# A change to a kernel

A Trainium2 kernel in raw Bass. Each change is traced through the code before it is run; then its result is given, and at the end why.

## The inputs

From the reference program:

~~~python
D_MODEL = 1024
BATCH = 1
SEQ = 256
DEPTH = 2
CHUNK = 64
HG_HEADS = 4
HG_DK = 128
HG_W = HG_HEADS * HG_DK
RET_HEADS = 4
RET_DK = 128
RET_DV = 256
RET_QK = RET_HEADS * RET_DK
RET_V = RET_HEADS * RET_DV
ML_HEADS = 4
ML_DK = 128
ML_DV = 256
ML_QK = ML_HEADS * ML_DK
ML_V = ML_HEADS * ML_DV
CONV_W = 4
D_FF = 4 * D_MODEL
EPS = 1e-6
GATE_CAP = 15.0
ROPE_BASE = 10000.0
N_EVEN = (DEPTH + 1) // 2
N_ODD = DEPTH // 2
EVEN_IN = 4 * HG_W + 2 * RET_QK + 2 * RET_V
EVEN_OUT = HG_W + RET_V
ODD_IN = 2 * ML_QK + 2 * ML_V + 2 * ML_HEADS
DEPTH_2 = 1
N_HEADS = 8
HEAD_DIM = 128
ATTN_WIDTH = N_HEADS * HEAD_DIM
CONV_WIDTH = 1024
CONV_K = 3
MOBA_BLOCK = 256
MOBA_TOPK = 3
Q_CHUNK = 8
N_BUCKETS = 32
MAX_DISTANCE = 128
IN_WIDTHS = (ATTN_WIDTH, ATTN_WIDTH, ATTN_WIDTH, ATTN_WIDTH,
             CONV_WIDTH, CONV_WIDTH, CONV_WIDTH, CONV_WIDTH,
             D_MODEL, D_MODEL)
IN_COLS = sum(IN_WIDTHS)
IN_OFFSETS = tuple(int(o) for o in np.cumsum(IN_WIDTHS)[:-1])
def setup_inputs(seed=0):
    out = dict(first_inputs(seed))
    for name, value in second_inputs(seed + 1).items():
        if name != "x":
            out[name + "_2"] = value
    return out
def setup_inputs(seed=0):
    import zlib
    import numpy as np
    out = dict(_drawn_inputs(seed))
    spreads = {}
    factors = {'hg_lower_bound': 2.934,
     'od_conv_b': 7.458,
     'norm_g_2': 8.0,
     'rel_bias_2': 64.0,
     'w_o_attn_2': 3.774}
    for name, (base, spread) in spreads.items():
        noise = np.random.default_rng([zlib.crc32(name.encode()), seed]).standard_normal(out[name].shape)
        drawn = base * np.exp(spread * noise) if base else spread * noise
        out[name] = __import__('jax').numpy.asarray(drawn.astype(out[name].dtype))
    for name, factor in factors.items():
        out[name] = (out[name] * factor).astype(out[name].dtype)
    return out
~~~

## The kernel

This version passes the check below. Parts that the changes do not touch are left out, as marked.

~~~python
from contextlib import ExitStack
import numpy as np
import concourse.bass as bass
from concourse import mybir
F32 = mybir.dt.float32
F32R = mybir.dt.float32r
U8 = mybir.dt.uint8
ALU = mybir.AluOpType
ACT = mybir.ActivationFunctionType
AX_X = mybir.AxisListType.X
P = 128
D = 1024
SEQ = 256
# ... lines 14 to 17 left out
DK = 128
# ... lines 19 to 29 left out
T_COS, T_SIN = 0, 256
T_RET = 512
T_RESET = 1536
T_CAUSAL = 1792
T_UPPER = 2048
T_IDENT = 2176
T_ONEHOT = 2304
T_MASKS = 2560
T_END = 3584
LEVELS = (64, 32, 16, 8, 4, 2, 1)
R_NORM = 0
R_LOWER = 64
R_HG, R_RET = 76, 77
R_CONVW, R_CONVB = 79, 111
R_ML = 119
ROWS1 = 121
R2_C, R2_NORM, R2_BADA, R2_CONVW = 0, 8, 16, 40
ROWS2 = 64
def shape_tables():
    f32 = np.float32
    tbl = np.zeros((P, T_END), f32)
    half = P // 2
    inv = (f32(10000.0) ** (-np.arange(half, dtype=f32) / f32(half))).astype(f32)
    ang = (np.arange(SEQ, dtype=f32)[:, None] * inv[None, :]).astype(f32)
# ... lines 54 to 61 stand in the diff
        log_g = np.log1p(-np.exp2(-5.0 - h))
        dec = np.where(t >= s, np.exp(log_g * np.maximum(t - s, 0.0)), 0.0)
        tbl[:, T_RET + h * SEQ:T_RET + (h + 1) * SEQ] = dec * float(DK) ** -0.5
    tbl[:, T_RESET:T_RESET + SEQ] = (np.arange(SEQ) % CHUNK != 0)[None, :]
    tbl[:, T_CAUSAL:T_CAUSAL + SEQ] = np.where(t >= s, 0.0, MASKED)
    tbl[:, T_UPPER:T_UPPER + P] = t[:, :P] >= s
    tbl[:, T_IDENT:T_IDENT + P] = np.eye(P)
    n = np.arange(SEQ)
    large = 16 + (np.log(np.maximum(n, 1).astype(f32) / f32(16)) / f32(np.log(8.0)) * f32(16)).astype(np.int32)
    bucket = np.where(n < 16, n, np.minimum(large, 31))
    tbl[:32, T_ONEHOT:T_ONEHOT + SEQ] = np.arange(32)[:, None] == bucket[None, :]
    masks = np.zeros((P, len(LEVELS) + 1, P), f32)
    i = np.arange(P)
    for n_level, m in enumerate(LEVELS):
        same = (i[:, None] // (2 * m)) == (i[None, :] // (2 * m))
        masks[:, n_level] = same & (i[:, None] % (2 * m) < m) & (i[None, :] % (2 * m) >= m)
    masks[:, len(LEVELS)] = np.eye(P)
    tbl[:, T_MASKS:T_END] = masks.reshape(P, -1)
    return tbl
QK_ORDER = (0, 2, 1, 3)
def weight_units():
    us = []
    def cols(w, c0, n, role):
        us.extend(("F", w, 0, c0 + UCOLS * i, role, i) for i in range(n // UCOLS))
    def wide(w, c0, n, role, first=0):
# ... lines 87 to 91 left out
    wide("ev_w_in", 1024, 512, "hi")
    cols("ev_w_in", 2048, 512, "rq")
    cols("ev_w_in", 2560, 512, "rk")
# ... lines 95 to 111 left out
        for role, c0 in (("cc", 5120), ("cx", 6144), ("cb", 4096), ("cg", 7168)):
# ... lines 113 to 119 left out
def mlp(us, layer):
    for j in range(9):
# ... lines 122 to 125 left out
        elif j < 8:
# ... lines 127 to 130 left out
UNITS = weight_units()
NU = len(UNITS)
SLABS = {"F": KT, "C": KT, "T": 4, "B": 2}
EVAC = {"hf": "act", "hq": "act", "hi": "act", "rq": "dve", "rk": "dve", "rv": "act", "hgate": "act",
# ... lines 135 to 139 left out
for _u, (_kind, _, _, _, _role, _i) in enumerate(UNITS):
# ... lines 141 to 147 left out
    elif _kind == "T":
# ... lines 149 to 162 left out
def at(role, i=0):
    return next(u for u, it in enumerate(UNITS) if it[4] == role and it[5] == i)
def last_of(role):
    return max(u for u, it in enumerate(UNITS) if it[4] == role)
# ... lines 167 to 179 left out
for _u in range(-AHEAD, NU):
    for _s in splits_at(_u):
        _by = "ada" if UNITS[_s][0] == "C" else "dve"
# ... lines 183 to 187 left out
def build(nc, a, out):
    ctx = ExitStack()
    with ctx:
        cursor = [(nc.sbuf_base + 63) // 64 * 64]
        def place(name, shape, dt, at_byte=None):
            size = int(np.prod(shape[1:])) * (1 if dt == U8 else 4)
# ... lines 194 to 196 left out
            return nc.alloc_sbuf_tensor_at(name, list(shape), dt, offset=at_byte)
# ... lines 198 to 207 left out
        scr2 = place("scr2", (P, 4, 512), F32, y_at + 12288 + 4096)
# ... lines 209 to 228 left out
        lbs = place("lbs", (P, 4, HEADS), F32)
        gz = place("gz", (P, 2, 8), F32)
        gzb = place("gzb", (P, 8), F32)
        gcap = place("gcap", (P, 2, 8), F32)
        glf = place("glf", (P, 2, 4), F32)
        gB = place("gB", (P, 2, 4), F32)
        gg = place("gg", (P, 2, 4), F32)
        gm = place("gm", (P, 2, 4), F32)
        gden = place("gden", (P, 2, 4), F32)
        gdi = place("gdi", (P, 2, 4), F32)
        gc = place("gc", (P, TT, HEADS), F32)
        gs = place("gs", (P, KT), F32)
        mx = place("mx", (P, 2, 2), F32)
        sm = place("sm", (P, 2, 2), F32)
        assert cursor[0] <= nc.sbuf_usable_end, (cursor[0], nc.sbuf_usable_end)
        PS = [ctx.enter_context(nc.psum_tensor(f"bank{i}", [P, 512], F32)) for i in range(8)]
        scratch_dram = nc.dram_tensor("bias_scratch", (ATT_HEADS, 384), F32, kind="Internal").ap()
        gate_dram = nc.dram_tensor("gate_scratch", (1, D), F32, kind="Internal").ap()
        names = (
            "raw0 raw1 raw2 raw3 hi lo_dve used evac_act evac_dve "
            "d_x0 d_x1 d_rows d_small d_tables d_causal d_wg d_u d_bias d_out d_grow d_gate "
# ... lines 250 to 256 stand in the diff
        ).split()
        S = {n: ctx.enter_context(nc.semaphore("s_" + n)) for n in names}
        raw_sem = [S["raw0"], S["raw1"], S["raw2"], S["raw3"]]
        block = ctx.enter_context(nc.Block())
        wf = work[:, :, :].rearrange("p k t -> p (k t)")
        ar = arena[:, :]
        def view(lo, *dims):
            v = ar[:, lo:lo + int(np.prod(dims))]
            if len(dims) == 1:
                return v
            if len(dims) == 2:
                return v.rearrange("p (a b) -> p a b", a=dims[0])
            return v.rearrange("p (a b c) -> p a b c", a=dims[0], b=dims[1])
        rows1, rows2 = ar[:, 10240:10368], ar[:, 10368:10496]
        rel_in, onehot = ar[0:32, 10496:10504], ar[0:32, 10512:10768]
        u_row = ar[0:ATT_HEADS, 10768:11152]
        g_qk = view(0, HEADS, 2, SEQ)
        g_b = view(2048, HEADS * SEQ)
        g_v = view(3072, TT, 512)
        g_gate = view(4096, TT, 512)
        r_qk = view(5120, HEADS, 2, SEQ)
# ... lines 278 to 282 left out
        cosT, sinT = tables[:, 0:SEQ], tables[:, SEQ:2 * SEQ]
        ret_dec = tables[:, T_RET:T_RET + HEADS * SEQ].rearrange("p (h t) -> p h t", h=HEADS)
        reset = tables[:, T_RESET:T_RESET + SEQ]
        m_qk = view(0, 2 * HEADS, SEQ)
        m_v = view(2048, TT, D)
        m_og = view(4096, TT, D)
        m_raw = view(4096, 4, 2, SEQ)
        m_w = view(6144, HEADS, 384)
        m_s = view(7680, HEADS, 384)
        m_junk = view(9216, HEADS, TT, SEQ)
        causal, upper = tables[:, 0:SEQ], tables[:, SEQ:SEQ + P]
        gT, MT = wf[0:HEADS, 0:SEQ], wf[0:HEADS, SEQ:2 * SEQ]
        a_q, a_k = view(0, KT, SEQ), view(2048, KT, SEQ)
        a_v, a_g = view(4096, TT, D), view(6144, KT, SEQ)
        c_y = view(8192, KT, SEQ)
        c_u, c_t = view(10240, 512), view(10752, 512)
        merged, o_mc = view(0, TT, D), view(2048, TT, D)
        y_conv = view(8192, TT, D)
        fin_t, fin_gain, fin_gate = view(0, TT, D), view(4096, D), view(5120, D)
        fin_p, fin_junk = view(6144, TT, D), view(8192, TT, D)
        yg, junk_x, junk_y, grow = view(0, TT, D), view(2048, TT, D), view(6144, 4, 512), view(8192, D)
        h_shift = view(9216, KT, SEQ)
        work_t = wf.rearrange("p (t d) -> p t d", t=TT)
# ... lines 306 to 312 stand in the diff
            return [j for j in range(len(items)) if ITEM_UNITS[j] == u]
        def decays_to(i):
            return sum(lv != 7 for _, lv in items[:i + 1])
        def x_bank(k):
            return PS[4 + k // 2][:, (k % 2) * SEQ:(k % 2 + 1) * SEQ]
        def x_half(t, k):
            return PS[2 + 2 * t + k // 4][:, (k % 4) * P:(k % 4 + 1) * P]
        def h_count(n, t, k):
            return KT + 2 * KT * (n - 1) + KT * t + k + 1
        def x_count(n, t, half):
            return 4 * (n - 1) + 2 * t + half + 1
        def tokens(t):
            return slice(t * P, (t + 1) * P)
        LATE = (1, 2, 3)
        x_row = {1: view(10240, SEQ), 2: tables[:, 384:384 + SEQ], 3: view(10240, SEQ)}
        def x_rms(n):
            return x_row[n].unsqueeze(1).broadcast_to([P, 2, SEQ])
        def a_unit(h):
            return at("cc") - 1 + (3 * h) // 2
        def acc(t, half):
            return PS[4 + 2 * t + half]
        def r_bank(t, h):
# ... lines 335 to 337 left out
        def m_bank(t, half):
            return PS[(2, 3, 0, 1)[2 * t + half]]
        def half_of(half):
            return slice(512 * half, 512 * (half + 1))
        def y_pairs_before(p):
            return sum(PHASE_KT[q] // 2 for q in range(p))
        def y_source(p, i):
            return view({4: 8192, 5: 6144}[p] + 512 * i, 512)
        def turned(p, j):
            return PS[TURN_BANK[p][j]][:, :], TURNS[p][j]
        def turn_count(p, j):
            return {0: 0, 2: len(TURNS[0])}[p] + j + 1
        def hidden_turned(i):
            return PS[(2, 4)[i]][:, :]
        def turn_gain(p, j):
            c = R_HG if TURNS[p][j][0] >= 8 else (R_RET if p == 0 else R_ML) + TURNS[p][j][0] % 2
            return col1[:, c:c + 1]
        def blocks_of(x, blocks):
            a0, a1 = blocks
            return x[:, a0:a1 + 1:a1 - a0, :]
        def wait_acc(eng, p, t, half):
            if (t, half) == (1, 1):
# ... lines 360 to 365 stand in the diff
            eng.wait_ge(S["evac_act"] if EVAC[UNITS[u][4]] == "act" else S["evac_dve"], EVAC_AT[u, t])
        def wait_bank(eng, u, b):
            if BEFORE[u, b] is not None:
                wait_evac(eng, *BEFORE[u, b])
        def wait_used(eng, u):
            eng.wait_ge(S["used"], u + 1)
        def split_by(u):
            return LOW_OF[u][0]
        def wait_low(eng, u):
            eng.wait_ge(S["lo_" + LOW_OF[u][0]], LOW_OF[u][1])
        def unit_src(u):
            kind, w, r0, c0, _, _ = UNITS[u]
            n, cols = P * SLABS[kind], UELEMS // SLABS[kind]
            return a[w][r0:r0 + n, c0:c0 + cols].rearrange("(k p) c -> p k c", p=P)
        def part(t, u):
            if u in OWN and t is not raw:
                if u == OWN[0]:
                    return (hh if t is wh else hl)[:, :, :].rearrange("p k t -> p (k t)")
                return (wh_end if t is wh else wl_end)[:, :]
            return t[:, u % RING, :]
        def slot(t, u):
            return part(t, u).rearrange("p (k c) -> p k c", k=SLABS[UNITS[u][0]])
        def wait_home(eng, u):
# ... lines 389 to 393 left out
            elif u >= RING:
# ... lines 395 to 398 left out
        def _(eng):
            eng.dma_start(x[:, 0, :], a["x"][0:P, :]).then_inc(S["d_x0"], 16)
            eng.dma_start(ident[:, :], a["tbl"][:, T_IDENT:T_IDENT + P]).then_inc(S["d_rows"], 16)
            eng.dma_start(x[:, 1, :], a["x"][P:2 * P, :]).then_inc(S["d_x1"], 16)
            eng.dma_start(rows1[0:ROWS1, :], a["rows1"]).then_inc(S["d_rows"], 16)
            for u in range(NU):
                if u == 1:
                    eng.dma_start(rows2[0:ROWS2, :], a["rows2"]).then_inc(S["d_small"], 16)
                    eng.dma_start(rel_in, a["rel_bias"]).then_inc(S["d_small"], 16)
                    eng.dma_start(onehot, a["tbl"][0:32, T_ONEHOT:T_ONEHOT + SEQ]).then_inc(S["d_small"], 16)
                    eng.dma_start(g_lf, a["tbl"][:, T_MASKS:T_END]).then_inc(S["d_masks"], 16)
                if u == RING:
                    eng.dma_start(tables[:, :], a["tbl"][:, 0:T_CAUSAL]).then_inc(S["d_tables"], 16)
                    eng.dma_start(wg[:, :, :],
                                  a["od_w_in"][:, 3072:3080].rearrange("(k p) c -> p k c", p=P)).then_inc(S["d_wg"], 16)
                    eng.dma_start(gzb[:, :], a["gate_b"].broadcast_to([P, 8])).then_inc(S["d_wg"], 16)
                if u == at("mv"):
                    eng.wait_ge(S["y_ret"], 2)
                    eng.dma_start(tables[:, 0:384], a["tbl"][:, T_CAUSAL:T_CAUSAL + 384]).then_inc(S["d_causal"], 16)
                for n, (v, i) in enumerate((("up0", 3), ("up0", 8), ("up1", 3), ("up1", 8))):
                    if u == at(v, i):
                        if n % 2 == 0:
                            eng.wait_ge(S["yl_turn"], turn_count(n, len(TURNS[n]) - 1))
# ... lines 422 to 430 left out
                if u == at("out5"):
                    eng.wait_ge(S["aout"], ATT_HEADS)
                    eng.wait_ge(S["d_gate"], 16)
                    eng.dma_start(fin_gate, gate_dram.broadcast_to([P, D])).then_inc(S["d_gain"], 16)
                    eng.dma_start(fin_gain, a["final_gain"].broadcast_to([P, D])).then_inc(S["d_gain"], 16)
# ... lines 436 to 445 left out
            for t in range(TT):
                for half, done in enumerate((S["fin_act"], S["fin_dve"])):
# ... lines 448 to 452 left out
        def _(eng):
            def mm(o, l, r, start, stop):
                return eng.matmul(o, l, r, start=start, stop=stop, skip_group_check=True)
            def a_first(u):
                def both(w, h, k, first=False, last=False):
                    for g in range(2):
                        m = mm(bank(u)[:, g * SEQ:(g + 1) * SEQ], w[:, k, g * P:(g + 1) * P], h[:, k, :], first and g == 0, last)
                    return m
                for k in range(KT):
                    eng.wait_ge(S["hh"], k + 1)
                    both(slot(wh, u), hh, k, first=k == 0)
                for k in range(KT):
                    eng.wait_ge(S["hl"], k + 1)
                    both(slot(wh, u), hl, k)
                wait_low(eng, u)
                for k in range(KT):
                    m = both(slot(wl, u), hh, k, last=k == KT - 1)
                m.then_inc(S["used"], 1)
            def t_first(u, n):
                if n not in LATE:
                    x_turn(n, 0)
                for t in range(TT):
                    dst = PS[t][:, :]
                    wait_bank(eng, u, t)
                    for k in range(KT):
                        v = u + k // 4
                        if t == 0 and k % 4 == 0:
                            eng.wait_ge(S["hi"], SPLIT_OF[v] + 1)
                            wait_low(eng, v)
                        eng.wait_ge(S["hh"], h_count(n, t, k))
                        mm(dst, hh[:, k, tokens(t)], slot(wh, v)[:, k % 4, :], k == 0, False)
                        mm(dst, hh[:, k, tokens(t)], slot(wl, v)[:, k % 4, :], False, False)
                    for k in range(KT):
# ... lines 486 to 489 left out
                        m = mm(dst, hl[:, k, tokens(t)], slot(wh, v)[:, k % 4, :], False, k == KT - 1)
# ... lines 491 to 495 left out
            def hidden_turn(layer):
                eng.wait_ge(S["sq"], 16 * layer + 2)
# ... lines 498 to 503 left out
            def f_low_last(u):
                w_hi, w_lo, o = slot(wh, u), slot(wl, u), bank(u)
                wait_bank(eng, u, BANK_OF[u])
                for g in range(2):
                    for k in range(KT):
                        c, dst = slice(g * P, (g + 1) * P), o[:, g * SEQ:(g + 1) * SEQ]
                        mm(dst, w_hi[:, k, c], hh[:, k, :], (g, k) == (0, 0), False)
                        mm(dst, w_hi[:, k, c], hl[:, k, :], False, False)
# ... lines 512 to 516 left out
            def f_forward(u):
                w_hi, w_lo, o = slot(wh, u), slot(wl, u), bank(u)
                wait_bank(eng, u, BANK_OF[u])
                for g in range(2):
                    for k in range(KT):
                        c, dst = slice(g * P, (g + 1) * P), o[:, g * SEQ:(g + 1) * SEQ]
                        mm(dst, w_hi[:, k, c], hh[:, k, :], k == 0, False)
                        mm(dst, w_hi[:, k, c], hl[:, k, :], False, False)
                        m = mm(dst, w_lo[:, k, c], hh[:, k, :], False, k == KT - 1)
                m.then_inc(S["used"], 1)
            def t_forward(u):
                k0 = 4 * (UNITS[u][5] % 2)
                w_hi, w_lo = slot(wh, u), slot(wl, u)
                for t in range(TT):
                    if k0 == 0:
                        wait_bank(eng, u, t)
                    c, dst = slice(t * P, (t + 1) * P), PS[t][:, :]
                    for k in range(4):
                        mm(dst, hh[:, k0 + k, c], w_hi[:, k, :], k0 + k == 0, False)
                        mm(dst, hh[:, k0 + k, c], w_lo[:, k, :], False, False)
                        m = mm(dst, hl[:, k0 + k, c], w_hi[:, k, :], False, k0 + k == KT - 1)
# ... lines 538 to 540 left out
            def mod_sums(u):
                i = UNITS[u][5]
# ... lines 543 to 546 left out
            def b_part(u, t, half, first, last):
                role, i = UNITS[u][4:]
# ... lines 549 to 556 left out
            def b_forward(u):
                i = UNITS[u][5]
# ... lines 559 to 565 left out
            def b_end(u):
                for t in range(TT):
                    for half in range(2):
                        if PHASE[UNITS[u][4]] == 5 and (t, half) == (1, 1):
# ... lines 570 to 584 left out
            def b_last():
                first = at("out6")
                for t in range(TT):
                    eng.wait_ge(S["yl6"], 2 * t + 2)
                    for half in range(2):
                        for u in range(first, NU):
                            if (t, half) == (0, 0):
                                eng.wait_ge(S["hi"], SPLIT_OF[u] + 1)
# ... lines 593 to 600 left out
            def spread(dst, col):
                return mm(dst, col.broadcast_to([P, P]), ident[:, :], True, True)
# ... lines 603 to 631 left out
            def level_scores(i):
                half, lv = items[i]
                dst = PS[2 + i % 2]
# ... lines 635 to 638 left out
                for h in range(2):
                    for tt in range(TT):
# ... lines 641 to 644 left out
                        if lv == 8:
                            if tt == 0:
                                m = mm(dst[:, h * P:(h + 1) * P], kk[:, 0:P], qq[:, P:2 * P], True, True)
                        else:
                            c = slice(tt * P, (tt + 1) * P)
                            m = mm(dst[:, (2 * h + tt) * P:(2 * h + tt + 1) * P], kk[:, c], qq[:, c], True, True)
                m.then_inc(S["smm"], 1)
            def gated_out():
                eng.wait_ge(S["pred"], len(items))
                for t in range(TT):
                    for h in range(HEADS):
                        dst, d = PS[2 + t][:, h * DK:(h + 1) * DK], slice(h * DK, (h + 1) * DK)
                        if t == 0:
                            m = mm(dst, wf[:, (2 * h) * P:(2 * h + 1) * P], g_v[:, 0, d], True, True)
                        else:
                            mm(dst, wf[:, 1024 + h * P:1024 + (h + 1) * P], g_v[:, 0, d], True, False)
                            m = mm(dst, wf[:, (2 * h + 1) * P:(2 * h + 2) * P], g_v[:, 1, d], False, True)
                    m.then_inc(S["hout"], 1)
            def ret_scores():
                eng.wait_ge(S["rope"], 4)
                for h in range(HEADS):
                    rq, rk = r_qk[:, h, 0, :], r_qk[:, h, 1, :]
                    mm(PS[4 + h][:, 0:SEQ], rk[:, 0:P], rq, True, True)
                    m = mm(PS[4 + h][:, SEQ:SEQ + P], rk[:, P:2 * P], rq[:, P:2 * P], True, True)
                m.then_inc(S["rmm"], 1)
            def values_out(dst, t, v, h, probs):
                d = slice(h * RET_DV, (h + 1) * RET_DV)
                if t == 0:
                    return mm(dst, probs[:, 0:P], v[:, 0, d], True, True)
                mm(dst, probs[:, P:2 * P], v[:, 0, d], True, False)
                return mm(dst, probs[:, 2 * P:3 * P], v[:, 1, d], False, True)
            def turn(p, j):
                bank_j, blocks = turned(p, j)
                hg = blocks[0] >= 8
                eng.wait_ge(S["y_hg"] if hg else S["y_ret"] if p == 0 else S["y_ml"], 1 if hg else j // 2 + 1)
                src = m_og if p == 2 else g_gate if hg else r_gate
                for n, b in enumerate(blocks):
# ... lines 682 to 685 left out
                m.then_inc(S["turn"], 1)
# ... lines 687 to 694 left out
            def gate_cumsum():
# ... lines 696 to 699 left out
                mm(o[:, 36:40], ones[:, 0:1].broadcast_to([P, P]), glf[:, 0, :], True, False)
# ... lines 701 to 706 left out
            def gate_max():
                eng.wait_ge(S["M"], 1)
                for h in range(HEADS):
                    m = mm(PS[5 + h // 2][:, (h % 2) * SEQ:(h % 2 + 1) * SEQ],
                           ident[0:HEADS, h:h + 1].broadcast_to([HEADS, P]), MT, True, True)
# ... lines 712 to 757 left out
            for u in range(NU):
                kind, _, _, _, role, i = UNITS[u]
# ... lines 760 to 763 left out
                if kind != "C":
                    eng.wait_ge(S["hi"], SPLIT_OF[u] + 1)
# ... lines 766 to 769 left out
                elif u in LOW_LAST:
                    f_low_last(u)
                elif u in GROUP_AT:
                    t_first(u, GROUP_AT[u])
                elif u == at("hf"):
                    a_first(u)
                elif kind == "F":
                    f_forward(u)
                elif kind == "T":
                    t_forward(u)
                elif kind == "C":
                    mod_sums(u)
                else:
# ... lines 783 to 785 left out
                    elif p in (0, 2):
                        eng.wait_ge(S["yl_turn"], turn_count(p, TURNS_FOR[p][i] - 1))
# ... lines 788 to 795 left out
                    elif u + 1 not in ENDS:
# ... lines 797 to 803 left out
                if u == at("rgate"):
                    wait_evac(eng, last_of("rv"), 1)
                    eng.wait_ge(S["rdec"], HEADS)
                    for h in range(HEADS):
                        for t in range(TT):
                            m = values_out(r_bank(t, h), t, r_v, h, r_p[:, h, :])
                        m.then_inc(S["rout"], 1)
                if u == at("rgate", 2):
                    gated_out()
                if u == at("hgate"):
                    for j in range(4):
                        turn(0, j)
                if u == at("out0", 1):
                    turn(0, 4)
                    turn(0, 5)
# ... lines 819 to 831 left out
                if u == at("mog", 2):
                    turn(2, 0)
                    turn(2, 1)
                if u == at("out2"):
                    turn(2, 2)
                    turn(2, 3)
# ... lines 838 to 845 left out
        def _(eng):
            steps = [0]
            def link(ins):
                steps[0] += 1
                ins.then_inc(S["step_dve"], 1)
                eng.wait_ge(S["step_dve"], steps[0])
            def tt(o, x, y, op):
                return eng.tensor_tensor(o, x, y, op)
# ... lines 854 to 857 left out
            def split(u):
                eng.wait_ge(raw_sem[u % RING], 16 * (u // RING + 1))
                eng.wait_ge(S["hi"], SPLIT_OF[u] + 1)
# ... lines 861 to 863 left out
            def mod_rows(u):
# ... lines 865 to 867 left out
                w, o = slot(raw, u), mod_part(UNITS[u][5])
                link(ts(o, w[:, 0, :], cf[:, 0:1], None, ALU.mult))
                for k in range(1, KT - 1):
                    link(stt(o, w[:, k, :], cf[:, k:k + 1], o, ALU.mult, ALU.add))
                stt(o, w[:, KT - 1, :], cf[:, KT - 1:KT], o, ALU.mult, ALU.add).then_inc(S["lo_ada"], 1)
# ... lines 873 to 880 left out
            def prenorm_first():
                for t in range(TT):
                    link(x_root(0, t))
# ... lines 884 to 895 left out
            def x_new(p, t, last_gain):
                eng.wait_ge(S["ysd"], 2 * p + t + 1)
                link(last_gain)
                link(eng.reciprocal(rs[:, 2 + t:3 + t], sd[:, 2 + t:3 + t]))
                for half in range(2):
                    stt(x[:, t, half_of(half)], yg[:, t, half_of(half)], rs[:, 2 + t:3 + t], x[:, t, half_of(half)],
                        ALU.mult, ALU.add).then_inc(S["x_n"], 1)
            def x_scaled(n, t):
                link(x_root(n, t))
                for half in range(2):
                    ts(work_t[:, t, half_of(half)], x[:, t, half_of(half)], rs[:, t:t + 1], None, ALU.mult).then_inc(S["x_w"], 1)
            def h_low(n, t, part):
# ... lines 908 to 912 left out
                else:
                    c = slice(4 * part, 4 * part + 4)
                    for k in range(4 * part, 4 * part + 4):
                        m = ts(h_shift[:, k, tokens(t)], x_half(t, k), gain(n, k), mod[:, k:k + 1], ALU.mult, ALU.add)
                    link(m)
                    tt(hl[:, c, tokens(t)], h_shift[:, c, tokens(t)], hh[:, c, tokens(t)].bitcast(F32),
                       ALU.subtract).then_inc(S["hl"], 4)
            def hand_over(n, u):
# ... lines 921 to 938 left out
                    x_root(n, 1).then_inc(S["x_rs"], 1)
                    h_low(n, 0, 1)
                    h_low(n, 1, 0)
                    h_low(n, 1, 1)
                    split(u + 2)
                if n == 2:
                    eng.wait_ge(S["hl"], h_count(n, 1, KT - 1))
                    tt(work[:, :, :], hh[:, :, :].bitcast(F32), hl[:, :, :].bitcast(F32), ALU.add).then_inc(S["wk"], 1)
            eng.memset(ones[:, :], 1.0).then_inc(S["const"], 1)
            eng.memset(eps[:, :], EPS).then_inc(S["const"], 1)
            link(eng.memset(u_row, -MASKED))
            tensor = eng.tensor_copy
            low = [col1[:, R_LOWER + HEADS * r:R_LOWER + HEADS * (r + 1)] for r in range(3)]
            def small_columns():
                eng.wait_ge(S["colsT"], 2)
                tensor(col2[:, :], PS[3][:, SEQ:SEQ + ROWS2]).then_inc(S["cols"], 1)
                tensor(u_row[:, P - 1:P - 1 + SEQ], PS[3][0:ATT_HEADS, 0:SEQ]).then_inc(S["u"], 1)
                link(tt(lbs[:, 2, :], low[0], low[1], ALU.max))
                link(tt(lbs[:, 2, :], lbs[:, 2, :], low[2], ALU.max))
                for r in range(3):
                    tt(lb[:, r, :], low[r], lbs[:, 2, :], ALU.subtract).then_inc(S["low"], 1)
            prenorm_first()
# ... lines 961 to 978 stand in the diff
                ps = m_raw[:, i, :, :]
                wait_evac(eng, u)
                link(tt(ps, ps, x_rms(2), ALU.mult))
                for j in range(4):
                    for g in range(2):
                        c = 2 * pair + g
                        w = col1[:, R_CONVW + 8 * (3 - j) + c:R_CONVW + 8 * (3 - j) + c + 1]
                        y = m_qk[:, c, :]
                        if j == 0:
                            m = ts(y, ps[:, g, :], w, col1[:, R_CONVB + c:R_CONVB + c + 1], ALU.mult, ALU.add)
                        else:
                            m = stt(y[:, j:], ps[:, g, 0:SEQ - j], w, y[:, j:], ALU.mult, ALU.add)
                    if j < 3:
                        link(m)
                m.then_inc(S["conv"], 1)
            def short_conv(u):
                i = UNITS[u][5]
                wait_evac(eng, u - 1)
                tt(c_u, bank(u)[:, :], c_u, ALU.mult).then_inc(S["evac_dve"], 1)
                wait_evac(eng, u)
                for j in range(3):
                    for g in range(2):
# ... lines 1001 to 1005 left out
                        else:
                            m = stt(y[:, j:], x[:, 0:SEQ - j], w, y[:, j:], ALU.mult, ALU.add)
                    link(m)
            def level_decays(i):
# ... lines 1010 to 1018 left out
                def at_col(j, w):
                    return b[:, :, j:j + 1].broadcast_to([P, n, w])
# ... lines 1021 to 1023 left out
                elif m == 64:
                    tensor(e[:, :, 64:128], b[:, :, 64:128])
                    tt(e[:, :, 0:64], at_col(63, 64), b[:, :, 0:64], ALU.subtract).then_inc(S["diff"], 1)
                else:
                    tensor(e[:, :, 128:192], b[:, :, 128:192])
                    tt(e[:, :, 192:256], b[:, :, 192:256], at_col(191, 64), ALU.add)
                    link(tt(e[:, :, 0:64], at_col(63, 64), b[:, :, 0:64], ALU.subtract))
                    tt(e[:, :, 0:64], e[:, :, 0:64], at_col(127, 64), ALU.add)
# ... lines 1032 to 1049 left out
            def level_pick(i):
# ... lines 1051 to 1058 left out
                else:
                    eng.copy_predicated(
                        wf[:, half * 512:(half + 1) * 512].rearrange("p (n t) -> p n t", n=4),
                        masks[:, lv, :].unsqueeze(1).broadcast_to([P, 4, P]),
                        PS[2 + i % 2][:, :].rearrange("p (n t) -> p n t", n=4)).then_inc(S["pred"], 1)
            def att_logits(h):
# ... lines 1065 to 1069 left out
                o, ps = wf[:, 384 * (h % 2):384 * (h % 2 + 1)], PS[2 + h % 2]
                stt(o[:, 0:P], ps[:, 0:P], QK_SCALE, bias[:, h, P - 1::-1], ALU.mult, ALU.add)
                stt(o[:, P:P + SEQ], ps[:, P:P + SEQ], QK_SCALE, bias[:, h, SEQ - 1::-1], ALU.mult,
                    ALU.add).then_inc(S["lg"], 1)
# ... lines 1074 to 1077 left out
                link(eng.tensor_reduce(mx[:, h % 2, 1:2], o[:, P:P + SEQ], AX_X, ALU.max))
                ts(mx[:, h % 2, :], mx[:, h % 2, :], -1.0, None, ALU.mult).then_inc(S["mxn"], 1)
            def att_norm(h):
                eng.wait_ge(S["aexp"], h + 1)
                o = wf[:, 384 * (h % 2):384 * (h % 2 + 1)]
                link(eng.reciprocal(sm[:, h % 2, :], sm[:, h % 2, :]))
# ... lines 1084 to 1099 left out
            def merge(t):
                for half in range(2):
# ... lines 1102 to 1104 left out
                    link(tt(merged[:, t, c], acc(t, half)[:, :], merged[:, t, c], ALU.mult))
                    tt(merged[:, t, c], merged[:, t, c], o_mc[:, t, c], ALU.add).then_inc(S["merged"], 1)
# ... lines 1107 to 1118 left out
            def turn_low(p, j):
                bank_j, blocks = turned(p, j)
                eng.wait_ge(S["yh"], y_pairs_before(p) + j + 1)
                stt(blocks_of(yl, blocks), bank_j.rearrange("p (k t) -> p k t", k=2), turn_gain(p, j),
                    blocks_of(yh, blocks).bitcast(F32), ALU.mult, ALU.subtract).then_inc(S["yl_turn"], 1)
            def before(u):
# ... lines 1125 to 1128 left out
                if u == at("rv", 2):
                    eng.wait_ge(S["rmm"], 1)
                    for h in range(HEADS):
                        o = r_p[:, h, :]
                        tt(o[:, 0:SEQ], PS[4 + h][:, 0:SEQ], ret_dec[:, h, :], ALU.mult)
                        tt(o[:, SEQ:SEQ + P], PS[4 + h][:, SEQ:SEQ + P], ret_dec[:, h, 0:P], ALU.mult).then_inc(S["rdec"], 1)
                if u == at("rgate", 3):
                    eng.wait_ge(S["esd"], 1)
                    eng.reciprocal(rs[:, 8:24], sd[:, 8:24]).then_inc(S["ers"], 1)
                    eng.wait_ge(S["ers"], 1)
# ... lines 1139 to 1142 left out
                    m.then_inc(S["y_ret"], 1)
                if u == at("out0"):
# ... lines 1145 to 1149 left out
                    m.then_inc(S["y_hg"], 1)
# ... lines 1151 to 1153 left out
                if u == at("mqk", 1):
                    eng.wait_ge(S["gmm"], 1)
                    eng.wait_ge(S["d_wg"], 32)
                    for t in range(TT):
                        m = stt(gz[:, t, :], PS[4][:, 8 * t:8 * t + 8], rs[:, t:t + 1], gzb[:, :], ALU.mult, ALU.add)
# ... lines 1159 to 1161 left out
                if u == at("mqk", 3):
                    eng.wait_ge(S["gbm"], 1)
                    tt(gg[:, :, :], gz[:, :, 0:4], PS[4][:, 32:40].rearrange("p (t j) -> p t j", t=2), ALU.add)
                    tensor(gB[:, :, :], PS[4][:, 32:40].rearrange("p (t j) -> p t j", t=2)).then_inc(S["g"], 1)
                if u == at("mv", 2):
                    eng.wait_ge(S["gT"], 1)
                    link(tensor(gT, PS[7][0:HEADS, 0:SEQ]))
                    eng.tensor_tensor_scan(MT, gT, gT, 0.0, ALU.max, ALU.max).then_inc(S["M"], 1)
                for h in range(HEADS):
                    if u == at("mv", 3):
# ... lines 1172 to 1176 left out
                        stt(m_w[:, h, 0:SEQ], mb, gg[:, 0, h:h + 1], causal, ALU.subtract, ALU.add)
                        stt(m_w[:, h, SEQ:384], mb[:, P:SEQ], gg[:, 1, h:h + 1], causal[:, 0:P], ALU.subtract,
                            ALU.add).then_inc(S["warg"], 1)
# ... lines 1180 to 1182 left out
                if u == at("mog", 1):
                    eng.wait_ge(S["mout"], HEADS)
                    link(tensor(gden[:, :, :], PS[4][:, 64:72].rearrange("p (t h) -> p t h", t=2)))
                    link(stt(gdi[:, :, :], gden[:, :, :], -1.0, gden[:, :, :], ALU.mult, ALU.max))
                    eng.wait_ge(S["fl"], 1)
                    link(tt(gdi[:, :, :], gdi[:, :, :], gm[:, :, :], ALU.max))
                    link(eng.reciprocal(gden[:, :, :], gdi[:, :, :]))
                    eng.wait_ge(S["msq"], 2 * HEADS)
                    link(tt(gc[:, :, :], st[:, 8:16].rearrange("p (t h) -> p t h", t=2), gden[:, :, :], ALU.mult))
                    tt(gc[:, :, :], gc[:, :, :], gden[:, :, :], ALU.mult).then_inc(S["mvar"], 1)
                    eng.wait_ge(S["msd"], 1)
                    link(eng.reciprocal(rs[:, 8:16], sd[:, 8:16]))
                    link(tt(gc[:, :, :], rs[:, 8:16].rearrange("p (t h) -> p t h", t=2), gden[:, :, :], ALU.mult))
# ... lines 1196 to 1217 left out
            for u in range(-AHEAD, NU):
                role, i = UNITS[u][4:] if u >= 0 else ("", 0)
# ... lines 1220 to 1238 left out
                if u == -1:
# ... lines 1240 to 1242 left out
                    link(tt(lbs[:, 2, :], lb[:, 0, :], lb[:, 1, :], ALU.add))
                    link(tt(lbs[:, 2, :], lbs[:, 2, :], lb[:, 2, :], ALU.add))
                    link(eng.reciprocal(lbs[:, 3, :], lbs[:, 2, :]))
                    link(tt(lbs[:, 0, :], lb[:, 0, :], lbs[:, 3, :], ALU.mult))
                    link(ts(lbs[:, 1, :], lbs[:, 0, :], -1.0, 1.0, ALU.mult, ALU.add))
                if u < 0:
                    continue
                if SECOND.get(u) in LATE:
                    eng.wait_ge(S["x_bc"], SECOND[u])
                    link(tensor(x_row[SECOND[u]], PS[3][:, 0:SEQ]))
                for j, v in enumerate((at("mqk", 1), at("mqk", 2), at("mqk", 3), at("mv", 2))):
# ... lines 1254 to 1257 left out
                if role in ("rq", "rk"):
                    rope(u)
                elif role == "ada":
                    wait_used(eng, u)
                    c = slice(2 * i, 2 * i + 2)
                    tt(mod[:, c], PS[2][:, 8 + 2 * i:10 + 2 * i], col2[:, R2_BADA + 2 * i:R2_BADA + 2 * i + 2],
                       ALU.add).then_inc(S["mod"], 1)
                    if i == 7:
                        eng.wait_ge(S["mod"], 8)
                        link(stt(gs[:, :], mod[:, KT:2 * KT], 1.0, col2[:, R2_NORM:R2_NORM + KT], ALU.add, ALU.mult))
                elif role in ("up0", "up1"):
                    def halves(t):
                        return t.rearrange("p (g t) -> p g t", g=2)
                    stt(halves(wf[:, 512 * (i % RING):512 * (i % RING + 1)]), halves(bank(u)[:, :]), 0.0, x_rms(1 if role == "up0" else 3),
                        ALU.max, ALU.mult).then_inc(S["evac_dve"], 1)
                elif role == "cx":
                    short_conv(u)
                elif role == "cb":
                    tt(c_y[:, 2 * i:2 * i + 2, :].rearrange("p k t -> p (k t)"), bank(u)[:, :],
                       c_y[:, 2 * i:2 * i + 2, :].rearrange("p k t -> p (k t)"), ALU.mult).then_inc(S["evac_dve"], 1)
                elif role == "cg":
                    wait_evac(eng, u)
                    wait_evac(eng, u - 1)
                    pair = c_y[:, 2 * i:2 * i + 2, :].rearrange("p k t -> p (k t)")
                    tt(pair, pair, c_t, ALU.mult).then_inc(S["y_src"], 1)
                v = next((w for w in range(u - 1, -1, -1) if UNITS[w][0] != "C"), None)
                if role != "ada" and v is not None and UNITS[v][4] in ("up0", "up1"):
                    hidden_low(0 if UNITS[v][4] == "up0" else 1, UNITS[v][5])
                if u == at("hf", 1):
                    wait_evac(eng, u)
                    for h in range(HEADS):
                        m = ts(g_b[:, h * SEQ:(h + 1) * SEQ], g_qk[:, h, 1, :], lbs[:, 1, h:h + 1], lbs[:, 0, h:h + 1],
                               ALU.mult, ALU.add)
                    m.then_inc(S["f"], 1)
                    eng.wait_ge(S["f"], 1)
                    ts(g_qk[:, :, 1, :], g_b.rearrange("p (h t) -> p h t", h=HEADS), -1.0, 1.0, ALU.mult,
                       ALU.add).then_inc(S["k_hg"], 1)
                    eng.wait_ge(S["hl"], KT)
                    link(eng.memset(wf[:, 0:1024], 0.0))
                if u == at("hq"):
# ... lines 1298 to 1300 left out
                    for h in range(HEADS):
                        c = slice(h * SEQ, (h + 1) * SEQ)
                        m = eng.tensor_tensor_scan(g_b[:, c], reset, g_lf[:, c], 0.0, ALU.mult, ALU.add)
# ... lines 1304 to 1312 left out
                if u == at("rgate", 3):
# ... lines 1314 to 1317 left out
                    m.then_inc(S["y_ret"], 1)
# ... lines 1319 to 1327 left out
                if role == "mc" and i % 2 == 1:
# ... lines 1329 to 1333 left out
                    if i == 3:
                        link(m)
            eng.wait_ge(S["d_gain"], 32)
            for t in range(TT):
                for half in range(2):
                    c = half_of(half)
                    wait_acc(eng, 6, t, half)
                    link(tt(fin_p[:, t, c], acc(t, half)[:, :], fin_gate[:, c], ALU.mult))
                    tt(x[:, t, c], x[:, t, c], fin_p[:, t, c], ALU.add).then_inc(S["fin_x"], 1)
# ... lines 1343 to 1350 left out
        def _(eng):
            def act(o, x, f, **more):
                return eng.activation(o, x, f, **more)
            def high(u):
                eng.wait_ge(raw_sem[u % RING], 16 * (u // RING + 1))
                wait_home(eng, u)
                eng.copy(part(wh, u), part(raw, u)).then_inc(S["hi"], 1)
# ... lines 1358 to 1424 left out
            def y_high(p, i):
                if p == 4:
                    eng.wait_ge(S["y_src"], i + 1)
# ... lines 1428 to 1430 left out
                eng.copy(flat2(yh, i), y_source(p, i)).then_inc(S["yh"], 1)
            def turn_high(p, j):
                bank_j, blocks = turned(p, j)
                eng.wait_ge(S["turn"], turn_count(p, j))
                act(blocks_of(yh, blocks), bank_j.rearrange("p (k t) -> p k t", k=2), ACT.Copy,
                    scale=turn_gain(p, j)).then_inc(S["yh"], 1)
            def merged_high(t):
                for half in range(2):
                    eng.wait_ge(S["mturn"], 2 * t + half + 1)
                    eng.copy(yh[:, 4 * half:4 * half + 4, t * P:(t + 1) * P],
# ... lines 1441 to 1448 left out
            def t_evac(u, t):
                role, i = UNITS[u][4:]
# ... lines 1451 to 1465 left out
                else:
                    dst = {"hi": g_v, "hgate": g_gate, "rv": r_v, "rgate": r_gate, "mv": m_v, "mog": m_og, "av": a_v,
                           "mc": o_mc, "ma": merged}[role]
                    o = dst[:, t, half_of(i // 2)]
                    if role in ("hgate", "rgate"):
                        m = act(o, x_in, ACT.Silu)
                    elif role == "mv":
                        m = act(o, x_in, ACT.Copy, scale=rs[:, t:t + 1])
                    elif role == "mog":
                        m = act(o, x_in, ACT.Sigmoid, scale=rs[:, t:t + 1])
                    elif role in ("mc", "ma"):
                        m = act(o, x_in, ACT.Sigmoid)
                    else:
                        m = eng.copy(o, x_in)
                m.then_inc(S["evac_act"], 1)
            def before(u):
                if u == at("rgate", 1):
                    for h in range(HEADS):
                        eng.wait_ge(S["rout"], 2 * (h // 2) + 2)
                        for t in range(TT):
                            act(r_junk[:, h, t, :], r_bank(t, h), ACT.Square,
                                accum_out=st[:, 8 + 4 * t + h:9 + 4 * t + h]).then_inc(S["esq"], 1)
                if u == at("rgate", 3):
                    for t in range(TT):
                        eng.wait_ge(S["hout"], t + 1)
                        for h in range(HEADS):
                            act(g_junk[:, h, t, :], PS[2 + t][:, h * DK:(h + 1) * DK], ACT.Square,
                                accum_out=st[:, 16 + 4 * t + h:17 + 4 * t + h]).then_inc(S["esq"], 1)
                    eng.wait_ge(S["esq"], 2 * TT * HEADS)
                    root(sd[:, 8:16], st[:, 8:16], RET_DV)
                    root(sd[:, 16:24], st[:, 16:24], DK).then_inc(S["esd"], 1)
# ... lines 1497 to 1509 left out
                for j, v in enumerate((at("mv", 2), at("mv", 2), at("mv", 3), at("mv", 3))):
# ... lines 1511 to 1521 left out
                if u == at("mog", 1):
                    for h in range(HEADS):
                        eng.wait_ge(S["mout"], 2 * (h // 2) + 2)
                        for t in range(TT):
                            act(m_junk[:, h, t, :], ml_bank(t, h), ACT.Square, accum_out=st[:, 8 + 4 * t + h:9 + 4 * t + h]).then_inc(S["msq"], 1)
# ... lines 1527 to 1534 left out
                if role in ("up0", "up1") and i == 2:
                    layer = 0 if role == "up0" else 1
                    for pair in range(2):
                        eng.wait_ge(S["hturn"], 2 * layer + pair + 1)
                        eng.copy(flat2(yh, pair), hidden_turned(pair)).then_inc(S["yh"], 1)
                for h in range(ATT_HEADS):
                    if u == a_unit(h) + 4:
# ... lines 1542 to 1544 left out
                        eng.copy(wf[:, 768 + 384 * (h % 2):768 + 384 * (h % 2 + 1)], PS[4 + h % 2][:, 0:384]).then_inc(S["pt"], 1)
# ... lines 1546 to 1552 left out
            for u in range(-AHEAD, NU):
                role, i = UNITS[u][4:] if u >= 0 else ("", 0)
# ... lines 1555 to 1564 left out
                if u == at("out6"):
                    merged_high(1)
                if u == -1:
                    eng.wait_ge(S["low"], 3)
                    act(lb[:, :, :], lb[:, :, :], ACT.Exp).then_inc(S["lowe"], 1)
                before(u)
                if u < 0:
                    continue
                ps = bank(u)[:, :] if UNITS[u][0] == "F" else None
                pair = ps.rearrange("p (h t) -> p h t", h=2) if ps is not None else None
                if ps is not None and EVAC[role] == "act":
                    wait_used(eng, u)
                if role == "hf":
                    act(g_qk[:, 2 * i:2 * i + 2, 1, :], pair, ACT.Sigmoid).then_inc(S["evac_act"], 1)
                elif role == "hq":
                    act(g_qk[:, 2 * i:2 * i + 2, 0, :], pair, ACT.Silu).then_inc(S["evac_act"], 1)
                    if i == 1:
                        act(cf[:, :], col2[:, R2_C:R2_C + KT], ACT.Silu).then_inc(S["c_act"], 1)
                elif role in ("uw0", "uw1") and u in SECOND:
                    for t in range(TT):
                        wait_evac(eng, u, t)
                        act(wf[:, half_of(t)], wf[:, half_of(t)], ACT.Square).then_inc(S["sq"], 1)
# ... lines 1587 to 1592 stand in the diff
                    act(a_g[:, 2 * i:2 * i + 2, :], pair, ACT.Silu).then_inc(S["evac_act"], 1)
                elif role == "cc":
                    eng.wait_ge(S["y_src"], i)
                    eng.copy(c_u, ps).then_inc(S["evac_act"], 1)
                elif role == "cg":
                    if i >= 1:
                        eng.wait_ge(S["y_src"], i)
                    act(c_t, ps, ACT.Silu).then_inc(S["evac_act"], 1)
                elif role in ("up0", "up1"):
                    layer = 0 if role == "up0" else 1
                    c = slice(512 * (i % RING), 512 * (i % RING + 1))
                    wait_evac(eng, u)
                    act(wf[:, c], wf[:, c], ACT.Square).then_inc(S["sq"], 1)
                    eng.wait_ge(S["sq"], 16 * layer + i + 1)
                    if i >= RING:
                        wait_used(eng, at(f"out{2 * layer + 1}", i - RING))
                    eng.copy(flat2(yh, i % RING), wf[:, c]).then_inc(S["yh"], 1)
                elif role == "mqk":
                    eng.copy(m_raw[:, i, :, :], pair).then_inc(S["evac_act"], 1)
                if u == at("hf", 1):
                    eng.wait_ge(S["f"], 1)
                    eng.wait_ge(S["masks"], 1)
# ... lines 1615 to 1646 left out
        def _(eng):
# ... lines 1648 to 1650 left out
            for u in range(-AHEAD, NU):
                role, i = UNITS[u][4:] if u >= 0 else ("", 0)
# ... lines 1653 to 1658 left out
def kernel(**inputs):
# ... lines 1660 to 1662 left out
    tbl = shape_tables()
    def rows(*parts):
        return np.concatenate([np.ascontiguousarray(p).reshape(-1, P) for p in parts], 0)
    arrays = {
        "x": x["x"][0], "tbl": tbl,
# ... lines 1668 to 1679 left out
    aps = {k[3:]: nc.dram_tensor(k, v.shape, mybir.dt.from_np(v.dtype), kind="ExternalInput").ap()
# ... lines 1681 to 1685 left out
~~~

## The check

Each version is built for the chip and then run in the instruction-level simulator with its race detector on. The run must end, and the outputs must be finite and agree with the reference within bounds. A version can fail by a data race, a semaphore race, a deadlock, NaN or inf, wrong values, a read of memory that it has not written, or a refusal by the build. The simulator fills memory that was never written with NaN and refuses most reads of bytes that still belong to an earlier tile.

## Change 1, to the kernel above

~~~diff
--- before.py
+++ after.py
@@ -54,8 +54,8 @@
     cos, sin = np.cos(ang).T, np.sin(ang).T
     tbl[:half, T_COS:T_COS + SEQ] = cos
     tbl[half:, T_COS:T_COS + SEQ] = cos
-    tbl[:half, T_SIN:T_SIN + SEQ] = sin
-    tbl[half:, T_SIN:T_SIN + SEQ] = -sin
+    tbl[:half, T_SIN:T_SIN + SEQ] = -sin
+    tbl[half:, T_SIN:T_SIN + SEQ] = sin
     s = np.arange(P, dtype=np.float64)[:, None]
     t = np.arange(SEQ, dtype=np.float64)[None, :]
     for h in range(HEADS):
@@ -250,7 +250,7 @@
             "const d_masks masks cols colsT step_dve lo_ada mod x_ssq x_sd x_rs x_bc x_w x_n x_t hh hl hpart wk hturn "
             "ysq yb ysd yh yl_pool yl_dve yl6 acc mturn "
             "low lowe c_act f lf k_hg b diff e z smm pred hout t0 "
-            "rope rmm rdec rout msq esq esd ers y_ret y_hg turn yl_turn y_src sq "
+            "swap rope rmm rdec rout msq esq esd ers y_ret y_hg turn yl_turn y_src sq "
             "conv gmm gz gcap gsp gbm g gT M Mb fls fl warg w msc ms mout mvar msd mc y_ml qk "
             "u asc lg mxn gle aexp p tr pt aout aout_v mcm merged acc_free4 acc_free5 d_gain "
             "fin_x fin_ssq fin_b fin_sd fin_rs fin_g fin_act fin_dve"
@@ -306,7 +306,7 @@
         items = [(half, lv) for half in range(2) for lv in range(9)]
         def mod_part(i):
             return view(4096 + UCOLS * (i % 2), UCOLS)
-        ITEM_UNITS = [at("hi", 1) + n for n, c in enumerate((1, 1, 2, 1, 2, 2, 2, 2, 2, 2, 1)) for _ in range(c)]
+        ITEM_UNITS = [at("hi", 1) + n for n, c in enumerate((1, 1, 1, 1, 2, 2, 2, 2, 2, 2, 2)) for _ in range(c)]
         assert len(ITEM_UNITS) == len(items)
         SCAN_END = ITEM_UNITS[-1]
         def items_of(u):
@@ -360,6 +360,9 @@
                 wait_used(eng, last_of(f"out{p}"))
             else:
                 eng.wait_ge(S["acc"], 3 * p + 2 * t + half + 1)
+        def rope_at(u):
+            j = 2 * (UNITS[u][4] == "rk") + UNITS[u][5]
+            return j, scr2[:, 2 + j % 2, :].rearrange("p (h t) -> p h t", h=2)
         def flat2(t, i):
             return t[:, 2 * i:2 * i + 2, :].rearrange("p k t -> p (k t)")
         def wait_evac(eng, u, t=None):
@@ -961,18 +964,16 @@
             def rope(u):
                 i, which = UNITS[u][5], 0 if UNITS[u][4] == "rq" else 1
                 dst = r_qk[:, 2 * i:2 * i + 2, which, :]
-                tmp = scr2[:, 2 + i % 2, :].rearrange("p (h t) -> p h t", h=2)
+                j, swapped = rope_at(u)
                 ps = bank(u)[:, :].rearrange("p (h t) -> p h t", h=2)
-                half = P // 2
                 def both(x):
-                    return x.unsqueeze(1).broadcast_to([x.shape[0], 2, SEQ])
-                if i == 0 and which == 0:
+                    return x.unsqueeze(1).broadcast_to([P, 2, SEQ])
+                if j == 0:
                     eng.wait_ge(S["d_tables"], 16)
-                link(tt(dst, ps, both(cosT), ALU.mult))
-                link(tt(tmp[0:half], ps[half:P], both(sinT[half:P]), ALU.mult))
-                tt(tmp[half:P], ps[0:half], both(sinT[0:half]), ALU.mult).then_inc(S["evac_dve"], 1)
-                wait_evac(eng, u)
-                tt(dst, dst, tmp, ALU.add).then_inc(S["rope"], 1)
+                eng.wait_ge(S["swap"], 2 * j + 2)
+                tt(dst, ps, both(cosT), ALU.mult).then_inc(S["evac_dve"], 1)
+                link(tt(swapped, swapped, both(sinT), ALU.mult))
+                tt(dst, dst, swapped, ALU.add).then_inc(S["rope"], 1)
             def conv_taps(u):
                 i = UNITS[u][5]
                 pair = QK_ORDER[i]
@@ -1587,6 +1588,14 @@
                 elif UNITS[u][0] == "T" and i % 2 == 1 and u not in SECOND:
                     for t in range(TT):
                         t_evac(u, t)
+                elif role in ("rq", "rk"):
+                    wait_used(eng, u)
+                    j, swapped = rope_at(u)
+                    if j >= 2:
+                        eng.wait_ge(S["rope"], j - 1)
+                    half = P // 2
+                    for lo, hi in ((0, half), (half, 0)):
+                        eng.copy(swapped[lo:lo + half], pair[hi:hi + half]).then_inc(S["swap"], 1)
                 elif role in ("aq", "ak"):
                     eng.copy((a_q if role == "aq" else a_k)[:, 2 * i:2 * i + 2, :], pair).then_inc(S["evac_act"], 1)
                 elif role == "ag":
~~~

### Trace

1. The diff, hunk by hunk.
 - `shape_tables`: the signs of the two halves of `T_SIN` are exchanged. This touches DRAM `tbl` and, through it, `sinT`.
 - `names`: a semaphore `swap` is added.
 - `ITEM_UNITS`: the counts go from `(1,1,2,1,2,2,2,2,2,2,1)` to `(1,1,1,1,2,2,2,2,2,2,2)`. Level items touch PS[2], PS[3] and `wf`.
 - `rope_at(u)`: a new helper giving j and a view of `scr2[:, 2 + j % 2, :]`.
 - Vector `rope`: waits on `swap`, multiplies the bank by cos, multiplies `swapped` by sin in place, then adds.
 - Scalar loop: a new branch for `rq`/`rk` makes two 64-partition copies from the bank into `swapped`, each incrementing `swap`.

2. Signs. Before, `tmp[0:half]` was `ps[half:P]` times `sinT[half:P]`, which is -x2·sin, and the upper half was x1·(+sin). Now `swapped[0:64]` holds x2 and meets `sinT[0:64]` = -sin, while `swapped[64:128]` holds x1 and meets +sin. Both products are unchanged. The only printed reader of `sinT` is `rope`, so the flip is consistent.

3. Index j. For rq0, rq1, rk0, rk1 the expression `2 * (UNITS[u][4] == "rk") + UNITS[u][5]` gives 0, 1, 2, 3. The slots are 2, 3, 2, 3 of `scr2`, whose shape is (P, 4, 512). The old `2 + i % 2` gave the same sequence. One slot is 512 fp32, viewed as (P, 2, 256), and `pair` has the same shape. Nothing goes out of bounds.

4. Is the bank complete when ScalarE reads it? The generic wait `EVAC[role] == "act"` skips rq and rk, whose entry is "dve". The new branch has its own `wait_used(eng, u)`, which is `used >= u + 1`, raised by the unit's last matmul. `pair` is defined because rq and rk come from `cols`, kind "F". The earlier `elif` for kind "T" does not capture them. The read is ordered.

5. Can ScalarE and VectorE collide on the bank? The Trainium skill's PSUM page makes two engines on one bank and quadrant a collision even for reads. For j=0, ScalarE's copies bring `swap` to 1 and 2; VectorE waits for `2 * j + 2` = 2. For j=1 the values are 3 and 4 against 4; for j=3 they are 7 and 8 against 8. Only ScalarE increments `swap`, in its queue order, so a threshold cannot be met by a later pair. VectorE begins after both copies.

6. Is the bank released too soon? The cos multiply now carries `then_inc(S["evac_dve"], 1)`. It is VectorE's only PSUM read and follows both ScalarE reads through `swap`, so TensorE's `wait_bank` covers both engines. There was one `evac_dve` increment per rope unit before and there is one now, so `EVAC_AT` keeps its counts. VectorE also learns that the matmuls finished through the chain `used`, `swap`.

7. Is `dst` complete before the final add? The cos multiply is no longer linked. Next is `link(tt(swapped, swapped, both(sinT), ALU.mult))`, whose step increment is awaited, and then `tt(dst, dst, swapped, ALU.add)`. ScalarE and VectorE queues are strict FIFO, and the Trainium skill's VectorE page says one intervening DVE op, like a semaphore, removes the stale read. Here there is an intervening op and a wait on it. The passing `level_decays` signals several VectorE writes to `e` by its last increment in the same way. `swapped` itself is linked, and its in-place multiply uses identical input and output patterns, so element positions do not shift.

8. Slot reuse. At j=2 ScalarE writes slot 2 again. `if j >= 2: eng.wait_ge(S["rope"], j - 1)` asks for `rope >= 1`, which is raised by the add of j=0, the last reader of slot 2. At j=3 it asks for 2, the add of j=1. Only VectorE raises `rope`, so there is no ambiguity. `ret_scores` waits for 4 and still receives exactly four.

9. First use of slots 2 and 3: ScalarE now writes where VectorE wrote. Any earlier use of `scr2` is left out, so it cannot be checked directly. At rq0 ScalarE has `used` for that unit, which depends on TensorE passing `wait_low` for it, and hence on VectorE work before the matching split where VectorE makes that split. Later tenants still have the final rope read on VectorE as the last access. No conflict is printed.

10. Operands. Copying PSUM partitions 64–127 to SBUF 0–63, and the reverse, uses starts 0 and 64; the old VectorE multiply made the same move. The output is fp32 in SBUF, and ScalarE reads PSUM legally. `both(sinT)` now spans P and matches `swapped`. VectorE's two SBUF inputs start at partition 0. The `d_tables` wait remains at j==0 before the first table read of `rope`, and ScalarE does not read tables. One more semaphore adds little to the printed names.

11. Could the new waits form a cycle? VectorE at rq0 waits for ScalarE's dispatch of rq0. That needs TensorE's rq0 matmuls and ScalarE's preceding iterations. Those iterations need `diff` results, which VectorE issues in its units up to hi1. Conversely, at rk0 ScalarE needs only `rope >= 1`, from two units earlier.
 ScalarE waiting on a unit's matmuls inside its dispatch is not a new shape: for "T" units with odd i, such as rv1, it calls `t_evac` there, and rv1 also carries level items. Parts of the item loops on each engine are left out, so the exact place of scores and picks stays unseen. The printed edges all point to the same unit or an earlier one, giving no cycle.

12. Item counts. Old sum: 1+1+2+1+2+2+2+2+2+2+1 = 18. New sum: 1+1+1+1+2+2+2+2+2+2+2 = 18, equal to 2 × 9, so the assertion holds. Both tuples have 11 entries, so `SCAN_END` remains `at("hi",1)+10`.
 From hi1 the following units are rq0, rq1, rk0, rk1, rv0 to rv3, rgate0, rgate1. Item 2 stays in rq1; item 3 moves to rk0; 4 moves to rk1 beside 5. In the middle, rv1 takes 8 and 9 instead of 9 and 10. At the end, rgate1 takes 16 and 17 instead of 17 alone.

13. Does the later placement break a consumer? `gated_out` waits `pred >= len(items)` and is issued after unit rgate2, one unit past `SCAN_END`. Item 17 already stood in rgate1. The item newly placed there, 16, is level 7, which `decays_to` excludes from decay counting (`lv != 7`). All items keep their order, so the parity `PS[2 + i % 2]` and the cumulative counts keep theirs. ScalarE's squares in `before` of rgate1 already coexisted with item 17. This suspicion closes on the printed lines.

14. Weighing. The riskiest new access is ScalarE's write into `swapped` together with its read of the rope bank. Reading is closed by `wait_used(eng, u)`, the handover by `eng.wait_ge(S["swap"], 2 * j + 2)`, and reuse by `eng.wait_ge(S["rope"], j - 1)`. The residual doubts are the unseen earlier tenant of `scr2` slots 2 and 3 and the unseen item loops. The arithmetic, counts and printed orders all hold, so a pass is forecast.

Verdict before the run: it passes the check (chance of passing: 86 in 100).

### Result

The version passed the check.

## Why change 1 passed

A near version failed with a data race:

~~~text
PsumBankConflict: PSUM bank conflict (core 0): DVE READ(bank0) and the earlier Activation READ(bank0) both use PSUM bank 0, partitions 0-31, and nothing orders them: the earlier instruction is Activation instruction #37 and engine DVE is only synchronized with Activation instructions through #35.
Prior Instruction I-9078 : ACT TensorCopy out=[dt.float32@scr2_58_set+132096:[[2048, 64], [1, 512]]] in=[dt.float32@bank0_set:[[512, 64], [1, 512]]]  update:S[s_swap]++1
[cut]
~~~

From that version to this one:

~~~diff
--- before.py
+++ after.py
@@ -971,8 +971,7 @@
                 if j == 0:
                     eng.wait_ge(S["d_tables"], 16)
-                tt(dst, ps, both(cosT), ALU.mult)
                 eng.wait_ge(S["swap"], 2 * j + 2)
-                tt(swapped, swapped, both(sinT), ALU.mult).then_inc(S["evac_dve"], 1)
-                wait_evac(eng, u)
+                tt(dst, ps, both(cosT), ALU.mult).then_inc(S["evac_dve"], 1)
+                link(tt(swapped, swapped, both(sinT), ALU.mult))
                 tt(dst, dst, swapped, ALU.add).then_inc(S["rope"], 1)
             def conv_taps(u):
~~~

The tightest place is the rope bank, which ScalarE now reads for the half-swap and VectorE reads for the cosine product. The skill's PSUM page counts two engines on one bank and quadrant as a collision, reads against reads included; the message applies that rule. The order comes from `eng.wait_ge(S["swap"], 2 * j + 2)` standing before `tt(dst, ps, both(cosT), ALU.mult).then_inc(S["evac_dve"], 1)`. ScalarE raises `swap` twice per unit, so the wait reaches 2, 4, 6, 8 only after both copies of that unit.

In the near version the cosine product stood above that wait. The message names the result: a DVE READ of bank0 against the earlier Activation READ, a 64-partition copy into `scr2_58_set` that updates `s_swap`, with DVE synchronised only through Activation #35 while the copy is #37. The fix moves the product below the wait.

It also puts the `evac_dve` increment on VectorE's last bank read, by then ordered after both copies, so TensorE's bank wait covers both engines. `link` on the sine product finishes `swapped` before the add. Slot reuse is held by `eng.wait_ge(S["rope"], j - 1)`, with values 1 and 2 for j = 2 and 3.

On a chip. No chip run of this version is shown, and a pass in the simulator leaves that open.

The trace in hindsight. The forecast was right. Step 5 decided it: it raised the read-against-read collision and closed it with the `swap` wait at 2, 4 and 8, the very order whose absence the near version's message reports. Step 6 closed the bank's release and step 8 the slot's reuse.



Step 9 rested on left-out lines for the earlier tenant of `scr2`, and steps 11 to 13 partly on left-out item loops; the pass settles these doubts for the simulator only.

To carry over. When a second engine starts reading a PSUM bank, check that every access of the first engine, plain reads too, is ordered against the other's accesses to the same bank and quadrant, as the `swap` wait does here, and that the bank's release signal follows both.
